# A change to a kernel

A Trainium2 kernel in raw Bass. Each change is traced through the code before it is run; then its result is given, and at the end why.

## The inputs

From the reference program:

~~~python
D_MODEL = 1024
BATCH = 1
SEQ = 256
DEPTH = 2
HEAD_DIM = 64
N_FOX = 6
N_DSA = 5
N_SB = 5
N_IDX_HEADS = 8
IDX_DIM = 64
TOPK_MAX = 256
N_MEM = 256
N_CA_HEADS = 4
CA_HEAD_DIM = 128
D_FF = 2816
ROPE_THETA = 10000.0
Q_BLOCK = 128
NORM_EPS = 1e-6
N_BRANCH = 3
HALF_STEP = 0.5
FGATE_BIAS_OFFSET = 3.0
FOX_W = N_FOX * HEAD_DIM
DSA_W = N_DSA * HEAD_DIM
SB_W = N_SB * HEAD_DIM
CA_W = N_CA_HEADS * CA_HEAD_DIM
IN_SPLITS = (3 * FOX_W, N_FOX, 3 * DSA_W, N_IDX_HEADS * IDX_DIM, IDX_DIM, N_IDX_HEADS, 3 * SB_W, N_BRANCH * D_MODEL)
D_IN = 3 * FOX_W + N_FOX + 3 * DSA_W + N_IDX_HEADS * IDX_DIM + IDX_DIM + N_IDX_HEADS + 3 * SB_W + N_BRANCH * D_MODEL
MIX_WIDTH = D_MODEL
SSD_HEADS = 8
SSD_HEAD_DIM = 64
SSD_INNER = SSD_HEADS * SSD_HEAD_DIM
SSD_GROUPS = 2
SSD_STATE = 128
SSD_CONV = 4
SSD_CHUNK = 256
SSD_XBC = SSD_INNER + 2 * SSD_GROUPS * SSD_STATE
SC_HEADS = 4
SC_HEAD_DIM = 64
SC_WIDTH = SC_HEADS * SC_HEAD_DIM
SC_CONV = 3
NSA_HEADS = 4
NSA_HEAD_DIM = 64
def setup_inputs(seed=0):
    out = dict(first_inputs(seed))
    for name, value in second_inputs(seed + 1).items():
        if name != "x":
            out[name + "_2"] = value
    return out
def setup_inputs(seed=0):
    import zlib
    import numpy as np
    out = dict(_drawn_inputs(seed))
    spreads = {}
    factors = {'ca_norm': 6.855,
     'mem_norm': 6.093,
     'ssd_d_2': 5.052,
     'ssd_norm_w_2': 3.205,
     'cmp_k_pos_2': 64.0,
     'cmp_v_pos_2': 28.475,
     'ffn_norm_w_2': 3.147,
     'ffn_conv_b_2': 3.199,
     'final_norm_w_2': 8.691,
     'ffn2_norm': 3.374}
    for name, (base, spread) in spreads.items():
        noise = np.random.default_rng([zlib.crc32(name.encode()), seed]).standard_normal(out[name].shape)
        drawn = base * np.exp(spread * noise) if base else spread * noise
        out[name] = jnp.asarray(drawn.astype(out[name].dtype))
    for name, factor in factors.items():
        out[name] = (out[name] * factor).astype(out[name].dtype)
    return out
~~~

## The kernel

This version passes the check below. Parts that the changes do not touch are left out, as marked.

~~~python
import numpy as np
import concourse.bass as bass
from concourse import mybir
import itertools
from contextlib import ExitStack
F32 = mybir.dt.float32
I32 = mybir.dt.int32
ALU = mybir.AluOpType
ACT = mybir.ActivationFunctionType
AX = mybir.AxisListType
P = 128
D = 1024
S = 256
T = S // P
C = D // P
# ... lines 16 to 95 left out
    def value(self, name):
        return self.n.get(name, 0)
class Banks:
    def __init__(self, n, where):
        self.n, self.where, self.queue = n, where, [(b, None) for b in range(4)]
# ... lines 101 to 105 left out
    def first(self, these):
        self.count(len(self.queue))
        self.queue.sort(key=lambda entry: these.index(entry[0]) if entry[0] in these else len(these))
# ... lines 109 to 112 left out
        b, _ = self.queue.pop(0)
# ... lines 114 to 124 left out
        self.queue = [(b, r) for b, r in self.queue if b < 4]
        return sorted(last.items())
    def set_free(self, queue):
        self.count(len(self.queue))
        self.queue = queue
    def all_free(self):
        self.count(len(self.queue))
        self.queue = [(b, None) for b, _ in self.queue]
    def released(self, name="dve_released"):
        return self.n.value(name) + sum(r == name for _, r in self.queue)
def build(nc, io, out, plan, found):
    const_at, _ = constants()
    n_const = sum(w for _, w in const_at.values())
    ctx = ExitStack()
    with ctx:
# ... lines 140 to 144 left out
        xg = sb("xg", [P, C, S])
        hT = sb("hT", [P, C, S])
        memN = sb("memN", [P, C, S])
        rbc = sb("rbc", [P, S])
# ... lines 149 to 152 left out
        arena = sb("arena", [P, 11100])
# ... lines 154 to 162 left out
        a4 = sb("a4", [P, 4, S])
        b4 = sb("b4", [P, 4, S])
# ... lines 165 to 167 left out
        bank = [ctx.enter_context(nc.psum_tensor(f"bank{i}", [P, 512], F32)) for i in range(8)]
# ... lines 169 to 174 left out
        class Carve:
            def __init__(self, t, at=0):
                self.t, self.at = t, at
            def __call__(self, *dims):
                w = int(np.prod(dims))
                v = self.t[:, self.at:self.at + w]
                self.at += w
                assert self.at <= self.t.shape[1]
                if len(dims) == 2:
                    return v.rearrange("p (a b) -> p a b", b=dims[1])
                if len(dims) == 3:
                    return v.rearrange("p (a b c) -> p a b c", b=dims[1], c=dims[2])
                return v
# ... lines 188 to 202 left out
        ca = Carve(arena)
# ... lines 204 to 212 left out
        ca = Carve(arena)
        cqT, ckT, cv, coT = ca(CA_H, S), ca(CA_H, S), ca(T, CA_W), ca(CA_H, S)
        value_parts = [ca(3, P) for _ in range(2)]
        ca = Carve(arena)
# ... lines 217 to 231 left out
        ca = Carve(arena)
        sums = [ca(4, 512) for _ in range(3)]
        out_rows = ca(T, D)
        ups, up_parts = ca(4, S), ca(2, S)
        ca = Carve(arena, 3 * 4 * 512)
        mem_rows, mem_sq = ca(T, D), ca(T, D)
        ang = mem_sq.rearrange("p t (f s) -> p t f s", s=S)[:, :, 0:2, :]
        trn = mem_sq.rearrange("p t (f s) -> p t f s", s=S)[:, :, 2:4, :]
        posf = ca(S)
        gate_places = {name: v_.rearrange("p (k two) s -> p k (two s)", two=2)
                       for name, v_ in (("xg", xg[:, :, :]), ("gates", gates[:, 16:24, :]), ("scores", ixs))}
        exp_warm = sb("exp_warm", [P, 1])
        gate_aside = [a4[:, :, :].rearrange("p a b -> p (a b)")[:, 3 * P * k:3 * P * (k + 1)] for k in range(2)]
# ... lines 245 to 250 stand in the diff
        head_places = [cg(4, 512) for _ in range(2)]
        head_kept = [e4[:, 0:2, :], a4[:, 2:4, :]]
        head_aside = e4[:, 2:4, :].rearrange("p a b -> p (a b)")
        cw = Carve(work, T * CA_H * S)
        memory_t = [cw(4, P) for _ in range(4)]
        cg = Carve(g3)
        mem_sums = [cg(4, 512) for _ in range(3)]
        Th = work[:, 22 * S:22 * S + 2048].rearrange("p (i c s) -> p i c s", i=4, s=P)
        snaps = [t_[:, :, :].rearrange("p a b -> p (a b)").rearrange("p (i s) -> p i s", s=P) for t_ in (dmask, topw)]
        cs_ = Carve(small)
        ms, rstd, nhalf = cs_(2), cs_(2), cs_(2)
# ... lines 262 to 273 left out
        sem = {name: ctx.enter_context(nc.semaphore(name)) for name in (
            [f"weights_in{r}" for r in range(RING)]
            + ["ident_in", "x_in0", "x_in1", "consts_in",
# ... lines 277 to 290 left out
               "xg_ready",
# ... lines 292 to 297 left out
               "gate_tapped", "up_raw", "up_tapped", "conv_done", "silu_done", "up_convolved", "up_summed",
               "sums_made", "pair_read", "pair_staged", "product_done", "snapped", "t_ready", "tg_ready", "turn_done", "turn_kept",
               "halves_turned", "turned_used", "keys_turned", "keys_doubled", "kv_doubled",
# ... lines 301 to 307 stand in the diff
               "gate_ready",
               "mem_squared", "mem_rstd_done", "mem_scaled", "mem_ready", "memg_ready", "memt_ready", "weighed",
# ... lines 310 to 316 left out
        where = {}
# ... lines 318 to 357 left out
        SETS = ((4, 3, 2), (5, 6, 7))
        FIRST_SET = (0, 3, 2)
        def ffn_banks(f, early):
            return [bank[k][:, 0:P] for k in (FIRST_SET if f == early == 0 else SETS[f % 2])]
# ... lines 362 to 370 stand in the diff
            return gains[:, 16 * i + 8 * l + c:16 * i + 8 * l + c + 1]
        def gain2(l, at, c=0):
# ... lines 373 to 383 left out
        def tok_parts(cols):
            parts, a = [], 0
            for o, w, _ in cols:
                parts.append((a, o, w))
# ... lines 388 to 394 left out
            return w[:, 0:js, 0, 0, :], w[:, 0:js, 1, 0, :], w[:, 0:js, 0, 1, :], w[:, 0:js, 1, 1, :]
        def sums_of(i, n_, js, place=sums):
# ... lines 397 to 403 stand in the diff
        class Loader:
            def __init__(self, sp, n):
                self.sp, self.n, self.g, self.used = sp, n, 0, [None] * RING
            def slot(self, used_by):
                last = self.used.pop(0)
                self.used.append(used_by)
# ... lines 410 to 419 left out
            def down(self, w, l, rows, order=None):
                slots = -(-rows // (2 * P))
                tail = slots - tail_of(slots)
                for k in range(slots):
                    r = self.slot(("down_used", 1) if k < tail else ("acc_done", 4 if k == tail else 0))
                    v = ring[r][:, :].rearrange("p (c n) -> p c n", n=D)
                    first = P * order[2 * k] if order else 2 * P * k
# ... lines 427 to 434 left out
            def first(self, w_gu, between):
                r = self.slot(("up_done", 2))
                v = ring[r][:, :].rearrange("p (c n) -> p c n", n=S)
                for half, done in enumerate(("first_in", f"weights_in{r}")):
                    for a, o in ((0, 0), (P, D_FF)):
                        self.sp.dma_start(v[:, 4 * half:4 * half + 4, a:a + P],
                                          w_gu[0, 512 * half:512 * half + 512, o:o + P]
                                          .rearrange("(c p) n -> p c n", p=P)).then_inc(sem[done], 16)
                    if half == 0:
                        between()
# ... lines 445 to 458 left out
            def down_s(self, w_down, l, passes, short=False):
                for half in range(2):
                    for js in passes:
# ... lines 462 to 465 left out
                        first = 2 * P * js[0]
# ... lines 467 to 578 left out
        def _(pe):
# ... lines 580 to 582 left out
            def free(kind, releaser="dve_released"):
                last = banks.oldest()
                if last:
                    pe.wait_ge(sem[last[0]], last[1])
                return bank[banks.take(kind, releaser)]
# ... lines 588 to 594 left out
                        pe.wait_ge(sem["xg_ready"], n("xg_ready"))
# ... lines 596 to 711 left out
                    pe.wait_ge(sem["head_sums"], n("head_sums"))
# ... lines 713 to 717 left out
                            pe.wait_ge(sem["head_turned"], ahead)
                        if a is s2:
                            pe.wait_ge(sem["head_sums"], n("head_sums"))
                        for c in range(4):
                            mm = pe.matmul(out_, a[:, c, :], b_[:, c, :], start=(c == 0), stop=(c == 3))
                    mm.then_inc(sem["head_done"], 1)
                pe.wait_ge(sem["t_ready"], n("t_ready"))
# ... lines 725 to 734 left out
                    pe.wait_ge(sem["sums_made"], 2 * i + 2)
# ... lines 736 to 738 left out
                        pe.wait_ge(sem["dve_released"], first_read)
# ... lines 740 to 763 left out
                pe.wait_ge(sem["sums_made"], 2 * i + 2)
# ... lines 765 to 871 left out
                    pe.wait_ge(sem["xg_ready"], n("xg_ready"))
# ... lines 873 to 877 left out
                    pe.wait_ge(sem["xg_ready"], n("xg_ready"))
# ... lines 879 to 881 left out
                            mm.then_inc(sem["up_done"], 1)
                norm_step(1)
            sums_in = [sums]
            def ffn_s(between=None, early=EARLY_S, sums_free=False):
# ... lines 886 to 901 left out
                            .then_inc(sem["up_done"], 1)
# ... lines 903 to 905 left out
                    pe.wait_ge(sem["t_ready"], n("t_ready"))
                b11, b12, b21, b22 = src[:, 0:4, 0:P], src[:, 0:4, P:S], src[:, 4:8, 0:P], src[:, 4:8, P:S]
                t1, t2, t3, t4 = (Th[:, k, :, :] for k in range(4))
                for f in range(early, N_F):
                    slots.next(2)
                    a11, a12, a21, a22 = blocks_up(slots.r)
                    i = len(sum_slots)
                    s1, s2, s3, s4 = sums_of(i, P, 4, sums_in[0])
                    ra, rb, rc = ffn_banks(f, early)
                    def ahead(k):
                        if k in (1, 2):
                            pe.wait_ge(sem["sums_made"], 2 * i + k)
                        if f == 1 and k == 1:
                            norm_step(1.5 if two_norms[0] else 1)
                            factors_in[0] = 5
                    if f > early:
                        pe.wait_ge(sem["gu_ready"], gu0 + f - 1)
                    snap0 = n.value("snapped")
                    if f == early == 0:
                        pe.wait_ge(sem["sums_made"], 2 * i + 2)
# ... lines 926 to 942 left out
            def first_products(blocks, weight_sums, halves, token_sums, tiles, snap0):
                a11, a12, a22 = blocks
# ... lines 945 to 947 left out
                ra, rb, rc = tiles
# ... lines 949 to 955 left out
                        mm.then_inc(sem["product_done"], 1)
                lo, hi, all_ = (0, 1), (2, 3), (0, 1, 2, 3)
                factors_in[0] = 1
                if low_first:
                    pe.wait_ge(sem["xg_ready"], x0 + 1)
                    part(ra, a11, b11, lo, True, False)
                    pe.wait_ge(sem["xg_ready"], x0 + 2)
                    part(ra, a11, b11, hi, False, True)
                    pe.wait_ge(sem["xg_ready"], x0 + 3)
                    part(rc, s4, b22, lo, True, False)
                    part(rb, a12, b21, lo, True, False)
                    pe.wait_ge(sem["xg_ready"], x0 + 4)
                    part(rc, s4, b22, hi, False, True)
                else:
                    pe.wait_ge(sem["xg_ready"], x0 + 2)
# ... lines 971 to 973 left out
                    pe.wait_ge(sem["xg_ready"], x0 + 4)
# ... lines 975 to 978 left out
                pe.wait_ge(sem["t_ready"], t0 + 1)
                pe.wait_ge(sem["snapped"], snap0 + 1)
                part(ra, s2, t2, all_, False, True)
                pe.wait_ge(sem["snapped"], snap0 + 2)
                part(rc, s1, t1, all_, False, True)
                pe.wait_ge(sem["t_ready"], t0 + 2)
                pe.wait_ge(sem["snapped"], snap0 + 3)
# ... lines 986 to 988 left out
                pe.wait_ge(sem["t_ready"], t0 + 3)
                pe.wait_ge(sem["snapped"], snap0 + 4)
                part(ra, a22, t4, all_, False, True)
            def products(seven, snap0, bank_read=None):
                for i, (a, b_, out_, snap, start) in enumerate(seven):
                    if bank_read:
                        bank_read(i)
                    if snap:
                        pe.wait_ge(sem["snapped"], snap0 + snap)
                    for c in range(4):
                        mm = pe.matmul(out_, a[:, c, :], b_[:, c, :], start=(start and c == 0), stop=(c == 3),
                                       skip_group_check=True)
                    mm.then_inc(sem["product_done"], 1)
            def ffn2_s():
                gu0, gate0, snap0 = n.value("gu_ready"), n.value("gate_ready"), n.value("snapped")
                for p, f in enumerate(ORDER2[:EARLY2]):
                    if p == EARLY2 - 1:
                        slots.next(2)
                        first_slot = (slots.r, slots.loaded)
                    view, loaded = slots.next(2)
                    view = view.rearrange("p (c n) -> p c n", n=S)
                    pe.wait_ge(*loaded)
                    for half in range(2 if f < 21 else 1):
# ... lines 1012 to 1018 stand in the diff
                    else:
                        slots.next(2)
                    a11, a12, a21, a22 = blocks_up(slots.r)
# ... lines 1022 to 1038 stand in the diff
                    pe.wait_ge(sem["gate_ready"], gate0 + len(ORDER2) - tiles)
                    pe.wait_ge(sem["snapped"], snap0 + 5 * (last_ - tiles))
                down_s(PASS, lambda: read(1), lambda: read(0), lambda: pe.wait_ge(sem["gu_ready"], gu0 + len(ORDER2)),
                       short=True)
                banks.all_free()
                n("gate_ready", len(ORDER2))
                n("snapped", 5 * last_)
                n("gu_ready", len(ORDER2))
                chunk_order[0] = (4, 5, 0, 1, 6, 7, 2, 3)
            def down_s(passes, first_banks, second_banks=None, all_gu=None, short=False):
                tg0, pairs_ = n.value("tg_ready"), passes[-1][-1] + 1
                for half in range(2):
# ... lines 1051 to 1054 left out
                    for js in passes:
                        slots.next(4 if short and js == passes[-1] else 2)
                        a11, a12, a21, a22 = blocks_down(slots.r, len(js))
                        i = len(sum_slots)
                        s1, s2, s3, s4 = sums_of(i, S, len(js), sums_in[0])
                        pe.wait_ge(sem["sums_made"], 2 * i + 2)
# ... lines 1061 to 1063 left out
                        def product(name, where_, part, k):
                            j = js[k]
                            moving = dict(P1=guT[:, 2 * j, 0:P], P2=guT[:, 2 * j + 1, 0:P], P3=guT[:, 2 * j + 1, P:S],
                                          P4=Tg[:, j, 3, :], P5=Tg[:, j, 0, :], P6=Tg[:, j, 1, :], P7=Tg[:, j, 2, :])[name]
                            for m in range(2):
                                mm = pe.matmul(bank[4 * half + where_][:, S * part + P * m:S * part + P * (m + 1)],
                                               stat[name][:, k, P * m:P * (m + 1)], moving,
                                               start=(j == 0 and part == 0 and m == 0), stop=(j == pairs_ - 1),
                                               skip_group_check=True)
                            return mm
# ... lines 1074 to 1213 left out
                        pe.wait_ge(sem["dve_released"], outputs_kept)
# ... lines 1215 to 1232 left out
                    pe.wait_ge(sem["sums_made"], 2 * i + 2)
# ... lines 1234 to 1236 left out
                        pe.wait_ge(sem["dve_released"], branches_read)
# ... lines 1238 to 1246 left out
                            pe.wait_ge(sem["t_ready"], all_merged - 1 if snap == 1 else all_merged)
                        if snap:
                            pe.wait_ge(sem["snapped"], snap0 + snap)
# ... lines 1250 to 1253 left out
                            mm.then_inc(sem["product_done"], 1)
# ... lines 1255 to 1272 left out
                    def ahead(k):
                        if q == 0 and k == 4:
                            norm_step(0)
                        if q == 0 and k == 5:
                            pe.wait_ge(sem["pair_read"], read0)
                        if q == 1 and k == 0:
                            norm_step(1)
                        if q == 2 and k == 0:
                            pe.wait_ge(sem["t_ready"], n("t_ready"))
                        if q == 2 and k == 5:
                            pe.wait_ge(sem["pair_read"], read0 + 2)
                    pe.wait_ge(sem["sums_made"], 2 * i + 2)
# ... lines 1285 to 1311 left out
                    pe.wait_ge(sem["sums_made"], 2 * i + 2)
# ... lines 1313 to 1336 left out
                down(coT, CA_H, lambda k: (sem["dve_released"], weighed + k + 1))
# ... lines 1338 to 1393 left out
                pe.wait_ge(sem["dve_released"], banks.released())
# ... lines 1395 to 1434 left out
                pe.wait_ge(sem["dve_released"], keys_kept)
# ... lines 1436 to 1551 left out
            pe.wait_ge(sem["xg_ready"], n.value("xg_ready"))
# ... lines 1553 to 1560 left out
            pe.wait_ge(sem["xg_ready"], n.value("xg_ready"))
# ... lines 1562 to 1565 left out
        def _(act):
# ... lines 1567 to 1574 left out
                        act.activation(xg[:, 7, :], xT[:, 7, :], ACT.Copy, scale=gained(7)).then_inc(sem["xg_ready"], 1)
# ... lines 1576 to 1587 left out
                        act.wait_ge(sem["product_done"], p0 + product)
                        act.activation(snaps[q % 2][:, k, :], src_, ACT.Copy).then_inc(sem["snapped"], 1)
# ... lines 1590 to 1617 left out
                act.wait_ge(sem["head_done"], n("head_done"))
# ... lines 1619 to 1622 left out
                    act.wait_ge(sem["head_added"], k0 + k)
                act.activation(head_aside[:, 0:3 * P], y_[:, 0:3 * P], ACT.Copy).then_inc(sem["act_released"], 1)
                act.drain().then_inc(sem["head_copied"], 1)
# ... lines 1626 to 1683 left out
                        act.wait_ge(sem["product_done"], p0 + product)
                        act.activation(snaps[q % 2][:, k, :], src_, ACT.Copy, scale=SCALE1.get(names[j], 1.0))\
                           .then_inc(sem["snapped"], 1)
# ... lines 1687 to 1693 left out
                act.wait_ge(sem["product_done"], n("product_done", 7) - 4)
# ... lines 1695 to 1736 left out
            def ffn_s(between=None, early=EARLY_S):
                def silu(f):
                    act.wait_ge(sem["gate_ready"], n("gate_ready"))
                    act.activation(e4[:, f % 4, :], a4[:, f % 4, :], ACT.Silu).then_inc(sem["gate_sigmoid"], 1)
# ... lines 1741 to 1746 left out
                for f in range(early, N_F):
                    ra, _, rc = ffn_banks(f, early)
                    keep = snaps[f % 2]
                    p0 = n.value("product_done")
                    for k, (product, src) in enumerate(((1, ra), (2, rc), (3, ra), (5, ra))):
                        if f and k == (3 if early or f == 1 else 2):
                            silu(f - 1)
                        act.wait_ge(sem["product_done"], p0 + product)
                        act.activation(keep[:, k, :], src, ACT.Copy).then_inc(sem["snapped"], 1)
# ... lines 1756 to 1759 left out
            def ffn2_s(l):
# ... lines 1761 to 1764 left out
                def gate_tap(p):
                    act.wait_ge(sem["gate_ready"], n("gate_ready"))
                    first_tap(e4[:, p % 4, :], a4[:, p % 4, :], p, 0).then_inc(sem["gate_tapped"], 1)
                def up_part(p, tap):
# ... lines 1769 to 1772 left out
                    if tap == 1:
                        act.wait_ge(sem["up_convolved"], n.value("up_convolved"))
                        n("up_convolved")
                    act.activation(up_parts[:, tap, :], b4[:, p % 4, :], ACT.Copy, scale=vecs2[:, l, c:c + 1])                       .then_inc(sem["up_tapped"], 1)
                def silu(p):
                    w = min(P, D_FF2 - ORDER2[p] * P)
                    act.wait_ge(sem["conv_done"], n("conv_done"))
                    act.activation(a4[P - w:P, p % 4, :], e4[0:w, p % 4, :], ACT.Silu).then_inc(sem["silu_done"], 1)
                for p in range(EARLY2 - 1):
                    gate_tap(p)
                    act.wait_ge(sem["up_raw"], n("up_raw"))
                    for tap in (2, 1, 0):
                        up_part(p, tap)
# ... lines 1786 to 1792 stand in the diff
                    keep = snaps[p % 2]
                    p0 = n.value("product_done")
                    def snap(k, product, src):
                        if p < len(ORDER2):
                            act.wait_ge(sem["product_done"], p0 + product)
                            act.activation(keep[:, k, :], src, ACT.Copy).then_inc(sem["snapped"], 1)
# ... lines 1799 to 1807 stand in the diff
                    if q:
# ... lines 1809 to 1815 stand in the diff
                        act.drain()
                        n("product_done", 7)
# ... lines 1818 to 1931 left out
                        act.wait_ge(sem["product_done"], p0 + product)
                        act.activation(snaps[q % 2][:, k, :], src_, ACT.Copy).then_inc(sem["snapped"], 1)
# ... lines 1934 to 1937 left out
                    act.wait_ge(sem["product_done"], n("product_done", 7) - 4)
# ... lines 1939 to 1994 left out
        def _(pool):
            n = Counts()
            def power(dst, src, w, done="rstd_done"):
                pool.wait_ge(sem["ms_done"], n("ms_done"))
                pool.tensor_tensor(dst, src, nhalf[:, 0:1].to_broadcast([P, w]), ALU.pow).then_inc(sem[done], 1)
# ... lines 2000 to 2022 left out
            def memory_sums():
                t1, t2, t3, t4 = memory_t
                b11, b12, b21, b22 = memG[:, 0:4, 0:P], memG[:, 0:4, P:S], memG[:, 4:8, 0:P], memG[:, 4:8, P:S]
# ... lines 2026 to 2033 left out
            def gate_turned():
                pool.wait_ge(sem["pairs_kept"], n("pairs_kept"))
                b11, b12, b21, b22 = hT[:, 0:4, 0:P], hT[:, 0:4, P:S], hT[:, 4:8, 0:P], hT[:, 4:8, P:S]
# ... lines 2037 to 2043 left out
            def sums_at(place, r, loaded):
                pool.wait_ge(sem[loaded[0]], loaded[1])
                a11, a12, a21, a22 = blocks_up(r)
# ... lines 2047 to 2064 left out
                sums_at("xg", *fox_slots[l]).then_inc(sem["fox_sums"], 1)
# ... lines 2066 to 2077 left out
            def head_turned(l):
                b11, b12, b21, b22 = xg[:, 0:4, 0:P], xg[:, 0:4, P:S], xg[:, 4:8, 0:P], xg[:, 4:8, P:S]
                t1, t2, t3, t4 = head_t
                pool.wait_ge(sem["xg_ready"], gained_at[l])
                pool.tensor_tensor(t1, b12, b11, ALU.subtract)
                pool.tensor_tensor(t3, b22, b12, ALU.subtract)
                pool.drain().then_inc(sem["head_turned"], 1)
# ... lines 2085 to 2087 left out
                pool.tensor_tensor(t4, b21, t2, ALU.subtract).then_inc(sem["head_turned"], 1)
            def head_adds(k):
                pool.wait_ge(sem["head_copied"], n("head_copied"))
                added(head_kept[k], head_aside)
                pool.drain().then_inc(sem["head_added"], 1)
# ... lines 2093 to 2121 left out
            def gates_spread():
                for f in range(N_F):
                    g = e4[:, f % 4, :]
                    pool.wait_ge(sem["gate_sigmoid"], n("gate_sigmoid"))
                    pool.tensor_tensor(g, g, rbc[:, :], ALU.mult).then_inc(sem["gate_spread"], 1)
# ... lines 2127 to 2132 left out
            for l in range(DEPTH):
# ... lines 2134 to 2158 left out
                for _ in range(2):
                    power(rstd[:, :], ms[:, :], 2)
                gates_spread()
            power(rstd[:, :], ms[:, :], 2)
# ... lines 2163 to 2168 stand in the diff
                    pool.tensor_tensor(d[:, 1:S], d[:, 1:S], up_parts[:, 1, 0:S - 1], ALU.add)
                    pool.drain()
                    pool.wait_ge(sem["up_tapped"], n("up_tapped"))
                    pool.tensor_tensor(d[:, 2:S], d[:, 2:S], up_parts[:, 0, 0:S - 2], ALU.add)                        .then_inc(sem["up_convolved"], 1)
                pool.memset(guT[0:HD, N_F - 1, :], 0.0)
                for p in range(EARLY2 - 1):
                    taps(p)
                due = [(max(ORDER2.index(2 * j), ORDER2.index(2 * j + 1)), j) for j in range(N_J)]
                for p in range(EARLY2, len(ORDER2)):
# ... lines 2178 to 2185 stand in the diff
                        turned_sum(j)
                    pool.drain()
# ... lines 2188 to 2191 left out
                n("gu_ready", len(ORDER2))
                n("snapped", 5 * (len(ORDER2) - EARLY2))
            def pair_turned():
                pool.wait_ge(sem["h_ready"], n("h_ready", 2))
                b11, b12, b21, b22 = hT[:, 0:4, 0:P], hT[:, 0:4, P:S], hT[:, 4:8, 0:P], hT[:, 4:8, P:S]
# ... lines 2197 to 2203 left out
            def pair_sums(l, k):
# ... lines 2205 to 2214 left out
                a11, a12, a21, a22 = blocks_up(r)
# ... lines 2216 to 2234 left out
            for l in range(DEPTH):
                if l:
                    power(rstd[:, :], ms[:, :], 2)
# ... lines 2238 to 2242 left out
                pair_sums(l, 2)
                pair_sums(l, 3)
# ... lines 2245 to 2251 stand in the diff
        def _(v):
            n = Counts()
# ... lines 2254 to 2257 left out
            def tt(out_, a, b, op):
                return v.tensor_tensor(out_, a, b, op)
# ... lines 2260 to 2270 left out
            def turn_x(step, cs):
                b11, b12, b21, b22 = xg[:, 0:4, 0:P], xg[:, 0:4, P:S], xg[:, 4:8, 0:P], xg[:, 4:8, P:S]
# ... lines 2273 to 2285 left out
            def boundary(kind, gained, scale=1.0, turn=False):
                for k in range(4):
# ... lines 2288 to 2290 left out
                    if kind == "turned":
                        ts(xg[:, 2 * k, :], b[:, 0, :], gained(2 * k), None, ALU.mult)
                        ts(xg[:, 2 * k + 1, :], b[:, 1, :], gained(2 * k + 1), None, ALU.mult)\
                            .then_inc(sem["xg_ready"], 1)
# ... lines 2295 to 2304 left out
                        .then_inc(sem["xg_ready"], 1)
# ... lines 2306 to 2311 left out
                                ins.then_inc(sem["t_ready"], 1)
# ... lines 2313 to 2403 left out
            def make_sums(between=None):
                i = made[0]
                made[0] += 1
                loaded, _, (r, js, place) = sum_slots[i]
                if i >= 3:
                    v.wait_ge(sem[sum_slots[i - 3][1][0]], sum_slots[i - 3][1][1])
                v.wait_ge(sem[loaded[0]], loaded[1])
                a11, a12, a21, a22 = blocks_up(r) if js is None else blocks_down(r, js)
                s1, s2, s3, s4 = sums_of(i, P, 4, place) if js is None else sums_of(i, S, js, place)
                tt(s1, a21, a22, ALU.add)
                tt(s3, a11, a21, ALU.subtract).then_inc(sem["sums_made"], 1)
                if between:
                    between()
                v.drain()
# ... lines 2418 to 2426 stand in the diff
                tt(t1, b12, b11, ALU.subtract)
                tt(t3, b22, b12, ALU.subtract)
                v.drain()
                tt(t2, b22, t1, ALU.subtract)
                v.drain()
                tt(t4, b21, t2, ALU.subtract).then_inc(sem["t_ready"], 1)
            def last_gains():
                v.tensor_copy(gains[:, 16:96], bank[4][:, S + 16:S + 96])
            def ffn_s(between=None, early_=EARLY_S, sums_free=False):
                def early_read(f):
                    j = f % 4
                    v.wait_ge(sem["up_done"], n("up_done"))
                    tt(a4[:, j, :], seen("dve", "up_done")[:, 0:S], rbc[:, :], ALU.mult)\
                        .then_inc(sem["dve_released"], 1)
                    v.drain().then_inc(sem["gate_ready"], 1)
                    v.wait_ge(sem["up_done"], n("up_done"))
                    tt(b4[:, j, :], seen("dve", "up_done")[:, 0:S], rbc[:, :], ALU.mult)\
                        .then_inc(sem["dve_released"], 1)
                def early(f):
# ... lines 2446 to 2448 left out
                    tt(guT[:, f, :], e4[:, j, :], b4[:, j, :], ALU.mult).then_inc(sem["gu_ready"], 1)
# ... lines 2450 to 2464 left out
                for f in range(early_, N_F):
                    j = f % 4
                    ra, rb, rc = ffn_banks(f, early_)
                    keep = snaps[f % 2]
                    p0, k0 = n.value("product_done"), n.value("snapped")
                    v.wait_ge(sem["snapped"], k0 + 3)
                    v.wait_ge(sem["product_done"], p0 + 4)
                    tt(a4[:, j, P:S], keep[:, 2, :], rc, ALU.add)
                    v.wait_ge(sem["product_done"], p0 + 6)
# ... lines 2474 to 2480 left out
                    ins.then_inc(sem["gate_ready"], 1)
                    def up_part():
                        v.wait_ge(sem["snapped"], k0 + 4)
# ... lines 2484 to 2495 left out
                        v.wait_ge(sem["product_done"], p0 + 7)
# ... lines 2497 to 2506 left out
            def boundary_s(kind, gained, scale, rope=False, last_products=None, turn=False):
# ... lines 2508 to 2517 left out
                def half(p):
                    def product(where_, part):
                        return bank[4 * p + where_][:, S * part:S * (part + 1)].rearrange("p (m s) -> p m s", s=P)
# ... lines 2521 to 2550 left out
                            .then_inc(sem["xg_ready"], 1)
# ... lines 2552 to 2573 left out
                if turn:
                    v.drain()
                    v.wait_ge(sem["xg_ready"], n.value("xg_ready"))
                    for step in (1, 2, 3, 4):
                        ins = turn_x(step, slice(2, 4))
                        if ins:
                            ins.then_inc(sem["t_ready"], 1)
# ... lines 2581 to 2586 left out
                tt(hT[:, 0, :], hT[:, 0, :], hT[:, 1, :], ALU.add).then_inc(sem["sums_ready"], 1)
            def col(l, c):
                return vecs2[:, l, c:c + 1]
            def ffn2_s(l):
                def raw(p):
                    v.wait_ge(sem["up_done"], n("up_done"))
                    tt(a4[:, p % 4, :], seen("dve", "up_done")[:, 0:S], rbc[:, :], ALU.mult)\
                        .then_inc(sem["dve_released"], 1)
                    v.drain().then_inc(sem["gate_ready"], 1)
                    if ORDER2[p] < 21:
                        v.wait_ge(sem["up_done"], n("up_done"))
                        tt(b4[:, p % 4, :], seen("dve", "up_done")[:, 0:S], rbc[:, :], ALU.mult)\
                            .then_inc(sem["dve_released"], 1)
                        v.drain().then_inc(sem["up_raw"], 1)
                def conv(p):
                    d, src, c = e4[:, p % 4, :], a4[:, p % 4, :], 66 + ORDER2[p]
                    v.wait_ge(sem["gate_tapped"], n("gate_tapped"))
                    stt(d[:, 1:S], src[:, 0:S - 1], col(l, c + 44), d[:, 1:S], ALU.mult, ALU.add)
                    v.drain()
                    stt(d[:, 2:S], src[:, 0:S - 2], col(l, c), d[:, 2:S], ALU.mult, ALU.add).then_inc(sem["conv_done"], 1)
                def product(p):
                    f = ORDER2[p]
                    w = min(P, D_FF2 - f * P)
                    v.wait_ge(sem["silu_done"], n("silu_done"))
                    if w == P:
                        v.wait_ge(sem["up_convolved"], n("up_convolved"))
                        up_ = ups[:, p % 4, :]
                    else:
                        up_ = e4[P - w:P, p % 4, :]
# ... lines 2616 to 2629 stand in the diff
                    keep = snaps[p % 2]
                    p0, k0 = n.value("product_done"), n.value("snapped")
                    v.wait_ge(sem["snapped"], k0 + 3)
# ... lines 2633 to 2640 stand in the diff
                        make_sums()
                        product(p - 2)
                    conv(p)
                    n("product_done", 7)
                    n("snapped", 5)
                def last_products():
                    for p in (2, 1):
                        product(len(ORDER2) - p)
                return last_products
            roped_tiles = [0]
            def rotated(b, w, blk, xr_, dst, in_bank=True):
# ... lines 2652 to 2654 left out
                    ins.then_inc(sem["dve_released"], 1)
                tt(a4[0:w, 1, :], xr_[0:w, buf, :], rope[0:w, blk, 1, :], ALU.mult).then_inc(sem["turned_used"], 1)
# ... lines 2657 to 2661 left out
            def proj1(l):
                def head_sums(k):
                    r, loaded = head_slots[len(HEADS1) * l + k]
                    a11, a12, a21, a22 = blocks_up(r)
# ... lines 2666 to 2668 left out
                    tt(s3, a11, a21, ALU.subtract).then_inc(sem["head_sums"], 1)
# ... lines 2670 to 2673 left out
                    tt(s4, a12, s2, ALU.subtract).then_inc(sem["head_sums"], 1)
                    yield
                def head_normed(k):
                    v.wait_ge(sem["head_added"], len(HEADS1) * l + k + 1)
# ... lines 2678 to 2680 left out
                first = head_sums(0)
# ... lines 2682 to 2688 left out
                b11, b12, b21, b22 = hT[:, 0:4, 0:P], hT[:, 0:4, P:S], hT[:, 4:8, 0:P], hT[:, 4:8, P:S]
# ... lines 2690 to 2694 left out
                tt(t4, b21, t2, ALU.subtract).then_inc(sem["t_ready"], 1)
# ... lines 2696 to 2699 left out
                        ALU.mult, ALU.mult).then_inc(sem["dve_released"], 1)
# ... lines 2701 to 2711 left out
                for q, tiles in enumerate(PAIRS1):
                    ra, rb, rc = (bank[k][:, 0:P] for k in SETS[q % 2])
                    keep = snaps[q % 2]
# ... lines 2715 to 2721 left out
                    ahead = q >= len(PAIRS1) - 2
# ... lines 2723 to 2725 left out
                    v.wait_ge(sem["snapped"], k0 + 3)
                    v.wait_ge(sem["product_done"], p0 + 4)
# ... lines 2728 to 2731 left out
                    v.wait_ge(sem["product_done"], p0 + 6)
# ... lines 2733 to 2735 left out
                    v.wait_ge(sem["snapped"], k0 + 4)
                    tt(d1[:, P:S], keep[:, 3, :], keep[:, 1, :], ALU.add)
                    v.wait_ge(sem["product_done"], p0 + 7)
# ... lines 2739 to 2752 left out
                v.wait_ge(sem["product_done"], n("product_done", 7))
# ... lines 2754 to 3044 left out
                def conv(i, src):
                    d = xbc[:, i, :]
                    ts(d, src, taps(40 + i), taps(48 + i), ALU.mult, ALU.add)
                    for back in (1, 2, 3):
                        v.drain()
                        ins = stt(d[:, back:S], src[:, 0:S - back], taps(40 + i - 8 * back), d[:, back:S],
                                  ALU.mult, ALU.add)
                    return ins
# ... lines 3053 to 3328 left out
~~~

## The check

Each version is built for the chip and then run in the instruction-level simulator with its race detector on. The run must end, and the outputs must be finite and agree with the reference within bounds. A version can fail by a data race, a semaphore race, a deadlock, NaN or inf, wrong values, a read of memory that it has not written, or a refusal by the build. The simulator fills memory that was never written with NaN and refuses most reads of bytes that still belong to an earlier tile.

## Change 1, to the kernel above

~~~diff
--- before.py
+++ after.py
@@ -245,6 +245,8 @@
         pair_places = [v_[:, :, :].rearrange("p (k two) s -> p k (two s)", two=2) for v_ in (xg, memN, xg, memN)]
         pair_kept = [zE[:, 0:2, :], scm[:, 4:6, :], zE[:, 0:2, :], zE[:, 2:4, :]]
         pair_aside = [pair_aside[k] for k in (1, 0, 1, 2)]
+        ca = Carve(arena, 3 * 4 * 512)
+        gained_t = [ca(4, P) for _ in range(4)]
         merged_t = [t_[:, a:a + 2, :].rearrange("p a (b s) -> p (a b) s", s=P) for t_ in (b4, e4) for a in (0, 2)]
         cg = Carve(g3)
         head_t = [cg(4, P) for _ in range(4)]
@@ -301,7 +303,7 @@
                "rstd2_done", "value_kept", "value_added", "tokens_kept", "first_sums", "first_paired", "first_kept", "first_added", "fox_sums", "fox_paired", "fox_kept", "fox_added",
                "h_ready",
                "gate_sigmoid", "gate_spread",
-               "head_turned", "head_sums", "head_done", "head_copied", "head_added",
+               "gained_turned", "head_turned", "head_sums", "head_done", "head_copied", "head_added",
                "pair_turned", "gained_used", "pair_sums", "pair_done", "pair_copied", "pair_added", "z_ready", "hidden_made",
                "pairs_kept", "scores_kept", "gate_turned", "gate_sums", "gate_paired", "gate_kept", "gate_kept_v", "gate_added",
                "gates_ready",
@@ -362,9 +364,9 @@
         MEM_SETS = ((6, 3, 7), (0, 2, 1), (4, 2, 5), (6, 3, 7))
         PASS = ((0,), (1, 2), (3, 4), (5, 6), (7, 8), (9, 10))
         LAST_ROWS = D_FF2 - P
-        ORDER2 = (0, 1, 21) + tuple(range(2, 21))
-        EARLY2 = 3
-        LOADS2 = (0, 1, 3, 2) + tuple(range(4, 22))
+        ORDER2 = (0, 21) + tuple(range(1, 21))
+        EARLY2 = 2
+        LOADS2 = (0, 2, 1) + tuple(range(3, 22))
         DOWN_P = (("P1", 0, 0), ("P6", 0, 1), ("P7", 1, 0), ("P4", 1, 1), ("P5", 2, 0), ("P3", 2, 1), ("P2", 3, 0))
         def gain(name, l, c=0):
             i = ("ffn1", "mix", "ca", "mem", "ffn2").index(name)
@@ -397,7 +399,7 @@
             return [place[i % 3][:, k, 0:js * n_].rearrange("p (j n) -> p j n", n=n_) for k in range(4)]
         def staged(q, j):
             return b4[:, 2 * j + q % 2, :]
-        sum_slots, gate_slots, pair_slots, first_slots, fox_slots, head_slots, gained_at = [], [], [], [], [], [], []
+        sum_slots, gate_slots, pair_slots, first_slots, fox_slots, head_slots, gained_at, gained_at2 = [], [], [], [], [], [], [], []
         def tail_of(slots):
             return min(2, slots)
         block = ctx.enter_context(nc.Block())
@@ -1012,7 +1014,7 @@
                         b = free("up_done")
                         up(b, view, half * P, P, xg, first=(p == 0 and half == 0)).then_inc(sem["up_done"], 1)
                         norm_step(2 * p + half)
-                pe.wait_ge(sem["t_ready"], n("t_ready"))
+                gained_at2.append(n.value("xg_ready"))
                 for q in range(len(ORDER2) - EARLY2):
                     if q == 0:
                         slots.r, slots.loaded = first_slot
@@ -1022,17 +1024,26 @@
                     i = len(sum_slots)
                     s1, s2, s3, s4 = sums_of(i, P, 4, sums_in[0])
                     ra, rb, rc = (bank[k][:, 0:P] for k in SETS[1 - q % 2])
-                    b11, b12, b21, b22 = hT[:, 0:4, 0:P], hT[:, 0:4, P:S], hT[:, 4:8, 0:P], hT[:, 4:8, P:S]
-                    t1, t2, t3, t4 = (Th[:, k, :, :] for k in range(4))
-                    pe.wait_ge(sem["sums_made"], 2 * i + 2)
+                    src = hT if q else xg
+                    b11, b12, b21, b22 = src[:, 0:4, 0:P], src[:, 0:4, P:S], src[:, 4:8, 0:P], src[:, 4:8, P:S]
+                    t1, t2, t3, t4 = (Th[:, k, :, :] for k in range(4)) if q else gained_t
+                    def ahead(k):
+                        if k in (1, 2):
+                            pe.wait_ge(sem["sums_made"], 2 * i + k)
+                        if q == 0 and k == 1:
+                            pe.wait_ge(sem["gained_turned"], n("gained_turned"))
+                    pe.wait_ge(sem[slots.loaded[0]], slots.loaded[1])
+                    if q == 0:
+                        pe.wait_ge(sem["gate_ready"], gate0 + 1)
                     if q == 1:
+                        pe.wait_ge(sem["t_ready"], n("t_ready"))
                         pe.wait_ge(sem["dve_released"], banks.released())
                     if q >= 2:
                         pe.wait_ge(sem["gate_ready"], gate0 + EARLY2 + q - 1)
                         pe.wait_ge(sem["snapped"], snap0 + 5 * (q - 1))
                     products(((a11, b11, ra, 0, True), (s1, t1, rc, 0, True), (s2, t2, ra, 1, False),
                               (s4, b22, rc, 2, False), (s3, t3, ra, 3, False), (a12, b21, rb, 0, True),
-                              (a22, t4, ra, 4, False)), snap0 + 5 * q)
+                              (a22, t4, ra, 4, False)), snap0 + 5 * q, ahead)
                     sum_slots.append((slots.loaded, ("product_done", n("product_done", 7)), (slots.r, None, sums_in[0])))
                 last_ = len(ORDER2) - EARLY2
                 def read(tiles):
@@ -1786,7 +1797,6 @@
                 for _ in range(2 * EARLY2 - 1):
                     n("up_done")
                     seen("act", "up_done")
-                silu(0)
                 for p in range(EARLY2, len(ORDER2) + 1):
                     q = p - EARLY2
                     ra, _, rc = (bank[k][:, 0:P] for k in SETS[1 - q % 2])
@@ -1799,9 +1809,7 @@
                     snap(0, 1, ra)
                     gate_tap(p - 1)
                     snap(1, 2, rc)
-                    if q == 0:
-                        silu(p - 2)
-                    else:
+                    if q:
                         act.wait_ge(sem["up_summed"], n("up_summed"))
                         up_part(p - 1, 2)
                     snap(2, 3, ra)
@@ -1809,7 +1817,11 @@
                         up_part(p - 1, 1)
                         up_part(p - 1, 0)
                     snap(3, 5, ra)
-                    silu(p - 1)
+                    if q == 1:
+                        silu(0)
+                        silu(1)
+                    if q:
+                        silu(p - 1)
                     if p < len(ORDER2):
                         act.wait_ge(sem["product_done"], p0 + 7)
                         act.activation(b4[:, p % 4, 0:P], ra, ACT.Copy).then_inc(sem["snapped"], 1)
@@ -2163,6 +2175,16 @@
             power(ms2[:, :], ms[:, :], 2)
             def ffn2_s(l):
                 gu0, snap0 = n.value("gu_ready"), n.value("snapped")
+                b11, b12, b21, b22 = xg[:, 0:4, 0:P], xg[:, 0:4, P:S], xg[:, 4:8, 0:P], xg[:, 4:8, P:S]
+                t1, t2, t3, t4 = gained_t
+                pool.wait_ge(sem["xg_ready"], gained_at2[l])
+                pool.tensor_tensor(t1, b12, b11, ALU.subtract)
+                pool.tensor_tensor(t3, b22, b12, ALU.subtract)
+                pool.drain()
+                power(rstd[:, :], ms[:, :], 2)
+                pool.tensor_tensor(t2, b22, t1, ALU.subtract)
+                pool.drain()
+                pool.tensor_tensor(t4, b21, t2, ALU.subtract).then_inc(sem["gained_turned"], 1)
                 def taps(p):
                     d = ups[:, p % 4, :]
                     pool.wait_ge(sem["up_tapped"], n("up_tapped"))
@@ -2178,8 +2200,12 @@
                     q = p - EARLY2
                     pool.wait_ge(sem["snapped"], snap0 + 5 * q + 4)
                     keep = snaps[p % 2]
-                    pool.tensor_tensor(b4[:, p % 4, P:S], keep[:, 3, :], keep[:, 1, :], ALU.add)\
-                        .then_inc(sem["up_summed"], 1)
+                    ins = pool.tensor_tensor(b4[:, p % 4, P:S], keep[:, 3, :], keep[:, 1, :], ALU.add)
+                    if q == 0:
+                        pool.drain()
+                        pool.wait_ge(sem["snapped"], snap0 + 5)
+                        ins = pool.tensor_tensor(b4[:, p % 4, :], b4[:, p % 4, :], rbc[:, :], ALU.mult)
+                    ins.then_inc(sem["up_summed"], 1)
                     if due[0][0] <= p - 3:
                         at, j = due.pop(0)
                         pool.wait_ge(sem["gu_ready"], gu0 + at + 1)
@@ -2245,7 +2271,6 @@
                 pair_adds(2)
                 pair_adds(3)
                 power(rstd[:, :], ms[:, :], 2)
-                power(rstd[:, :], ms[:, :], 2)
                 ffn2_s(l)
             power(rstd[:, :], ms[:, :], 2)
         @block.vector
@@ -2418,9 +2443,11 @@
                 tt(s2, s1, a11, ALU.subtract)
                 v.drain()
                 tt(s4, a12, s2, ALU.subtract).then_inc(sem["sums_made"], 1)
-            def turn_h(ts_=[Th[:, k, :, :] for k in range(4)]):
+            def turn_h(ts_=[Th[:, k, :, :] for k in range(4)], between=None):
                 for k in range(2):
                     tt(hT[:, 4 * k:4 * k + 4, :], xg[:, 4 * k:4 * k + 4, :], spread(4), ALU.mult)
+                if between:
+                    between()
                 v.drain()
                 b11, b12, b21, b22 = hT[:, 0:4, 0:P], hT[:, 0:4, P:S], hT[:, 4:8, 0:P], hT[:, 4:8, P:S]
                 t1, t2, t3, t4 = ts_
@@ -2616,14 +2643,9 @@
                     tt(guT[P - w:P, f, :], a4[P - w:P, p % 4, :], up_, ALU.mult).then_inc(sem["gu_ready"], 1)
                 row_factors(make_sums)
                 raw(0)
-                turn_h()
-                raw(1)
+                turn_h(between=lambda: raw(1))
+                make_sums()
                 conv(0)
-                raw(2)
-                conv(1)
-                make_sums()
-                product(0)
-                conv(2)
                 for p in range(EARLY2, len(ORDER2)):
                     j, q = p % 4, p - EARLY2
                     _, rb, rc = (bank[k][:, 0:P] for k in SETS[1 - q % 2])
@@ -2633,8 +2655,17 @@
                     v.wait_ge(sem["product_done"], p0 + 4)
                     tt(a4[:, j, P:S], keep[:, 2, :], rc, ALU.add)
                     v.wait_ge(sem["product_done"], p0 + 6)
-                    tt(a4[:, j, 0:P], keep[:, 0, :], rb, ALU.add).then_inc(sem["gate_ready"], 1)
-                    if p < len(ORDER2) - 1:
+                    ins = tt(a4[:, j, 0:P], keep[:, 0, :], rb, ALU.add)
+                    if q == 0:
+                        v.drain()
+                        ins = tt(a4[:, j, :], a4[:, j, :], rbc[:, :], ALU.mult)
+                    ins.then_inc(sem["gate_ready"], 1)
+                    if q == 0:
+                        make_sums()
+                        conv(1)
+                    elif p < len(ORDER2) - 1:
+                        if q == 1:
+                            product(0)
                         product(p - 2)
                         make_sums()
                     else:
~~~

### Trace

1. The hunks in diff order.
- `gained_t`: four [128,4,128] views of `arena` at columns 6144 to 8192.
- Adds semaphore `gained_turned`.
- `ORDER2`, `EARLY2` (3 to 2) and `LOADS2` change.
- New list `gained_at2`.
- PE `ffn2_s`: the `t_ready` wait moves to q=1. Trip q=0 reads `xg` and `gained_t`; the sums are awaited in `ahead`.
- ACT: the silu calls for tiles 0 and 1 move to q=1.
- Pool: makes `gained_t`, with one `power` call moved inside, and scales `b4` by `rbc` at q=0.
- DVE: `turn_h` gets `between`; the order of raw, conv, sums and product changes; `a4` is scaled by `rbc` at q=0.

2. Is the `gained_t` space free? `sums` takes 3*4*512 = 6144 columns, so `gained_t` starts exactly after it and ends at 8192, where `ups` begins; 8192 is below 11100. It overlaps `out_rows` and `mem_rows`. The names suggest memory rows used before cross attention and output rows used after the last layer, but their accesses are left out. The printed cross-attention carve reaches 4096 + 768 = 4864 columns. No conflict is visible.

3. Do the load order and slots agree? `ORDER2` is 0, 21, 1..20, which is 22 tiles. `LOADS2` is 0, 2, 1, 3..21, so position 2 (tile 1) loads before position 1 (tile 21). PE at p=1 = `EARLY2 - 1` calls `slots.next(2)` for `first_slot`, then `slots.next(2)` for tile 21. The orders match. Early `up_done` increments are 2+1 = 3 = `2 * EARLY2 - 1`. The loader's release lines are left out.

4. Is Pool's turn ordered? PE appends `n.value("xg_ready")` after its early products, and Pool waits on that value. t1 and t3 are drained before t2, and t2 before t4, whose increment PE awaits at k=1. The `power` between them needs `ms_done`; PE's early norm steps do not need `gained_turned`, so no cycle forms. The number of `power` calls is unchanged. All the operands are in SBUF, which suits Pool.

5. Is the arithmetic of q=0 right? The products use `xg` without the row factor. DVE multiplies all 256 columns of `a4[:, j, :]` by `rbc` after a drain. Pool adds the upper half of `b4`, drains, waits for `snap0 + 5` (ACT's copy of the lower half), and multiplies all 256 columns. ACT needs no `up_summed` at q=0, so that copy arrives. `rbc` is ordered for Pool through raw(0), `gate0 + 1`, PE and `snapped`. This closes.

6. Do the counts of weight sums close? DVE makes one in `row_factors`, one before the loop and 20 in it: 22. PE has 20 upward trips, leaving two ahead for down, as before (21 for 19). Loop trip q makes local sum q+2, which waits for its weight load and for product trip q-1.

7. Can DVE and ACT block each other at q=0 and q=1? conv(1) needs gate_tap(1), issued by ACT at q=0 after `snap(0, 1, ra)`. conv(2) at the end of q=0 needs gate_tap(2), issued by ACT at q=1 after that trip's first product, which needs no newer sum. At q=1 ACT finishes its snaps and then runs silu(0), silu(1) and silu(2); the convs it awaits are already issued. DVE's product(0) and product(1) at q=1 then proceed. PE's remaining q=1 work needs local sum 1, made before the loop. No cycle.

8. Are the later silus safe in the four-deep buffers? a4[0] is next written at q=2, after product(0) on DVE. e4[1], read by product(1), is next written by gate_tap(5), which awaits `gate_ready` from DVE's q=3. ups[0] is rewritten at ACT's q=3, after gate_tap(4) awaited DVE's q=2. All close.

9. Are the banks safe at the start? q=0 uses `SETS[1]` = 5, 6, 7 and waits `gate0 + 1`, which follows `row_factors` on DVE. q=1 uses 4, 3, 2 and waits for `t_ready` and all early `dve_released`. q=2 reuses 5, 6, 7 and waits for `gate0 + 3`, which is tile q=0, and `snapped` 5. This closes.

10. Are the banks safe at the end? The set is `SETS[1 - q % 2]`, so the parity of the last trip matters. Before, `len(ORDER2) - EARLY2` was 19 and the last q was 18, using (5, 6, 7); q=17 used (4, 3, 2). Now there are 20 trips: q=18 uses (5, 6, 7) and the last, q=19, uses (4, 3, 2), so ra=4, rb=3, rc=2.

11. What does down wait for? `down_s(PASS, lambda: read(1), lambda: read(0), ...)` passes read(1) as `first_banks`. read(1) waits for `gate0 + 22 - 1` = `gate0 + 21` and `snap0 + 5 * 19`, which covers trips up to q=18 only. Half 0 writes `bank[4 * half + where_]`, banks 0 to 3, and `DOWN_P` puts P5 and P3 in bank 2 and P2 in bank 3. Previously the uncovered last tile was in banks 5 to 7, which half 0 does not touch. Now it is in 2 and 3.

12. Does another wait order them? At q=19 DVE reads rc (bank 2) after `p0 + 4` and rb (bank 3) after `p0 + 6`, then signals `gate0 + 22`. PE's seventh product waits only for ACT's `snapped` 4. The first down pass `js = (0,)` waits for local sum 20, made in DVE's trip q=18, before either read. Its `guT` data and turned sum for pair 0 belong to tiles 0 and 1, produced many trips earlier. The wait for `gate0 + 22` is in read(0), whose name `second_banks` fits half 1. The call sites (1051 to 1054) are left out, but no printed wait gives the missing order. PE can therefore write bank 3 with `start` while DVE still reads it.

13. Is this a real conflict? P2's output covers columns 0:256 and rb covers 0:128 of the same bank, all partitions. The Trainium skill's PSUM page says the hardware does not arbitrate a TensorE write against a VectorE read of one bank and quadrant; it raises a collision. A race detector needs no unlucky timing to find the missing order.

14. The new scaling, turning and silu order hold up where their lines are printed. The odd-to-even change in trip count swaps the final PSUM set while read(1)/read(0) keep the old assignment. The forecast is a data race on banks 2 and 3 at the start of the second feed-forward's down projection. The remaining doubt is a stronger wait in the omitted lines.

Verdict before the run: it fails with a data race (chance of passing: 12 in 100).

### Result

The version failed with a data race.

~~~text
PsumBankConflict: PSUM bank conflict (core 0): PE WRITE(bank2) and the earlier DVE READ(bank2) both use PSUM bank 2, partitions 0-31, and nothing orders them: the earlier instruction is DVE instruction #2639 and engine PE is only synchronized with DVE instructions through #2636.
Prior Instruction I-22009 : DVE TensorTensor wait:S[product_done]>=1068 out=[dt.float32@a4_set+384:[[1024, 128], [1, 128]]] in=[dt.float32@topw_set+256:[[512, 128], [1, 128]], dt.float32@bank2_set:[[512, 128], [1, 128]]] op=AluOpType.add 
Current Instruction I-10144 :  PE Matmult out=[dt.float32@bank2_set:[[512, 128], [1, 128]]] in=[dt.float32@gates_set:[[6144, 128], [1, 128]], dt.float32@arena_set:[[11100, 128], [1, 128]]] start_tensor_calc=True stop_tensor_calc=False tile_size=(128, 128) tile_position=(0, 0) 
~~~

## Trying a fix

Steps 10 to 12 found this. DVE #2639, waiting for `product_done` 1068, is the last trip's `rc` read of bank 2; PE's Matmult is the down projection's P5, ordered only through #2636. Half 0 must await `read(0)`; swapping `SETS` would require new waits at q=0.

~~~diff
--- before.py
+++ after.py
@@ -1050,5 +1050,5 @@
                     pe.wait_ge(sem["gate_ready"], gate0 + len(ORDER2) - tiles)
                     pe.wait_ge(sem["snapped"], snap0 + 5 * (last_ - tiles))
-                down_s(PASS, lambda: read(1), lambda: read(0), lambda: pe.wait_ge(sem["gu_ready"], gu0 + len(ORDER2)),
+                down_s(PASS, lambda: read(0), lambda: read(0), lambda: pe.wait_ge(sem["gu_ready"], gu0 + len(ORDER2)),
                        short=True)
                 banks.all_free()
~~~

`read(0)` waits for `gate0 + 22` and `snap0 + 100`, after the last DVE reads of banks 2 and 3 and ACT's last copy from bank 4. Those signals need only upward products and earlier convolutions, so no cycle forms. No counter or allocation changes. The omitted call of `first_banks` likely stands before half 0's first write. The main risk is a further fault in buffers or loader releases that this race hid. Chance of passing: 77 in 100.

The patched version passed the check.

The pass supports the missing order as the fault; the patched version was not run on a chip. The patch cures it with more order than needed: P1, P6, P7 and P4 write banks 0 and 1, and would give up overlap with the last trip if the omitted call of `first_banks` stands before them, as the try takes it. Only the writes of banks 2 and 3 need the later wait, so "must" overstates it. "swapping `SETS` would require new waits" rests on left-out bank-queue lines. A swap with the early tiles kept off banks 4, 3 and 2 might be another cure.

## Why change 1 failed

PE's first write to a PSUM bank must be ordered, by a wait or a chain of waits, after another engine's last read of that bank on the same partitions. Before the change the last trip, q=18, used banks 5, 6 and 7, so `read(1)` was enough for half 0. On a chip the result can be wrong: the Trainium skill's PSUM page says such a meeting is not arbitrated, raises an error and mostly gives the reader wrong data. The overlap there was not run.

The trace in hindsight. Steps 10 to 12 hold and decided the case. Step 12 used bank 3 as its example; the message reports bank 2, which steps 11 and 12 also name. Step 12 left open a stronger wait in the omitted call-site lines; the failing run settles that none orders this pair. Steps 2 and 3 rested partly on left-out lines for the arena's other users and the loader's releases. The patched version keeps `gained_t` and the load order and passed the simulator, which reported no fault in either.

To carry over. When a change alters the trip count of a loop that alternates between PSUM bank sets, recompute which set the last trip uses and compare it with the wait that guards the next stage's first writes.
